# A change to a kernel

A Trainium2 kernel in raw Bass. Each change is traced through the code before it is run; then its result is given, and at the end why.

## The inputs

From the reference program:

~~~python
D_MODEL = 1024
BATCH = 1
SEQ = 512
DEPTH = 1
N_META = 16
SSM_WIDTH = D_MODEL // 2
SSM_GROUP = 16
SSM_GROUPS = SSM_WIDTH // SSM_GROUP
SSM_STATE = 64
MLSTM_WIDTH = D_MODEL // 2
MLSTM_HEADS = 4
MLSTM_HEAD_DIM = MLSTM_WIDTH // MLSTM_HEADS
MLSTM_CHUNK = 64
QK_CONV = 4
FFN_DIM = 2816
FFN_CONV = 3
NORM_EPS = 1e-6
PAD_LOG_INPUT_GATE = -1e4
IN_WIDTHS = (SSM_WIDTH, MLSTM_WIDTH, MLSTM_WIDTH, MLSTM_WIDTH, MLSTM_WIDTH, MLSTM_HEADS, MLSTM_HEADS, D_MODEL, D_MODEL)
IN_SPLITS = tuple(int(s) for s in np.cumsum(IN_WIDTHS)[:-1])
N_IN = int(sum(IN_WIDTHS))
HEAD_DIM = 64
N_HEADS = D_MODEL // HEAD_DIM
N_MOBA = N_HEADS // 4
N_FOX = (N_HEADS - N_MOBA) // 2
N_DIL = N_HEADS - N_MOBA - N_FOX
N_ALIBI = N_MOBA + N_DIL
MOBA_BLOCK = 256
MOBA_TOPK = 3
MOBA_QCHUNK = 32
FOX_QBLOCK = 128
DIL_PAIRS = ((128, 1), (512, 4), (2048, 16))
DIL_BLOCK = 128
D_FF = 4 * D_MODEL
QKV_COLS = 3 * D_MODEL
FOX_GATE_COLS = N_FOX * HEAD_DIM
W_MOBA = N_MOBA * HEAD_DIM
EPS = 1e-6
def setup_inputs(seed=0):
    out = dict(first_inputs(seed))
    for name, value in second_inputs(seed + 1).items():
        if name != "x":
            out[name + "_2"] = value
    return out
def setup_inputs(seed=0):
    import zlib
    import numpy as np
    out = dict(_drawn_inputs(seed))
    spreads = {}
    factors = {'g_mix_post': 3.292,
     'ssm_lambda_re': 8.0,
     'b_qk_conv': 4.444,
     'g_head_norm': 3.896,
     'g_ffn_pre': 3.214,
     'g_ffn_post': 4.757,
     'b_ffn_conv': 4.746,
     'attn_norm_2': 5.109,
     'b_forget_2': 3.489,
     'q_gain_2': 8.0,
     'k_gain_2': 8.0,
     'out_gain_2': 6.346,
     'mlp_norm_2': 4.356}
    for name, (base, spread) in spreads.items():
        noise = np.random.default_rng([zlib.crc32(name.encode()), seed]).standard_normal(out[name].shape)
        drawn = base * np.exp(spread * noise) if base else spread * noise
        out[name] = __import__('jax').numpy.asarray(drawn.astype(out[name].dtype))
    for name, factor in factors.items():
        out[name] = (out[name] * factor).astype(out[name].dtype)
    return out
~~~

## The kernel

This version passes the check below. Parts that the changes do not touch are left out, as marked.

~~~python
import math
from contextlib import contextmanager
import concourse.bass as bass
import numpy as np
from concourse import mybir
P = 128
D_MODEL = 1024
KT = D_MODEL // P
SEQ, META = 512, 16
T1 = SEQ + META
HALF = T1 // 2
SSM_W, SSM_GROUP, SSM_STATE = 512, 16, 64
PAIRS = SSM_W // SSM_GROUP // 2
CT = SSM_W // P
STEP = 4
CHUNKS = T1 // STEP
SEG = CHUNKS // 2
HEADS1 = 4
FFN_TILES = 2816 // P
HEADS2, HD = 16, 64
N_MOBA, N_FOX = 4, 6
EPS = 1e-6
NEG = -1e30
LOOK = 2
RING = 4
PRE, POST = (0, 2, 4, 5), (1, 3)
# ... lines 27 to 32 stand in the diff
VT_AFTER, VT_BANK = 15, (6, 6, 4, 6)
CONV_LAG = 5
U_U, U_GATES, U_Q, U_K, U_V, U_O, U_GA = 0, 4, 5, 9, 13, 17, 21
U_GLU = U_GA + 16
U_MERGE = U_GLU + 2
U_OUT = U_MERGE + KT
U_FFN = U_OUT + KT
FFN_CHUNKS = (8, 8, 6)
U_V2 = U_FFN + 2 * FFN_TILES + 3 * KT
# ... lines 42 to 48 left out
_COLS = [("g_mix_pre", 8), ("g_mix_post", 8), ("g_ffn_pre", 8), ("g_ffn_post", 8), ("b_qk", 8), ("w_qk", 32),
         ("g_head", 4), ("ssm_d", 4), ("attn_norm", 8), ("mlp_norm", 8), ("out_gain", 8), ("q_gain", 8),
         ("k_gain", 8), ("ffn_conv", 4 * FFN_TILES), ("lam_re", PAIRS), ("lam_im", PAIRS), ("log_dt", PAIRS),
# ... lines 52 to 65 left out
    def do(self, ins, sem=None):
        sem = sem or self.steps
        ins.then_inc(sem, 1)
        self.n[sem.name] = self.n.get(sem.name, 0) + 1
        self.last = (sem, self.value(sem))
    def fence(self):
        if self.last is not None:
            self.eng.wait_ge(*self.last)
    @contextmanager
    def loop(self, trips, per_trip):
        before = dict(self.n)
# ... lines 77 to 81 left out
        for sem, k in per_trip.items():
# ... lines 83 to 90 left out
def build(nc, w_units, x_t, cols_in, consts_in, sel_in, ssm_b_in, ssm_c_in, alibi_in, dil_in, out):
# ... lines 92 to 94 left out
    def fixed(name, shape, dt=fp32):
        t = nc.alloc_sbuf_tensor_at(name, [P] + shape, dt, offset=place[0])
        place[0] += (4 * math.prod(shape) + 31) // 32 * 32
        return t
    def region(size):
        at = place[0]
        place[0] += size
        return at
    def at(name, shape, where, dt=fp32):
        return nc.alloc_sbuf_tensor_at(name, [P] + shape, dt, offset=where)
# ... lines 105 to 115 left out
    consts = fixed("consts", [5, P])
    ident, ones, blk64, mask_st, mask_qk = (consts[:, j, :] for j in range(5))
    sel = fixed("sel", [4, P])
    cols = fixed("cols", [N_COLS])
    small = fixed("small", [500])
# ... lines 121 to 123 left out
    R = region(16 * T1 * 4 + 3 * 4 * T1 * 4)
# ... lines 125 to 130 left out
    b_t = [at(f"b_tmp{j}", [PAIRS * 32], Z2 + 2048 * j) for j in range(4)]
    b_raw = at("b_raw", [2, PAIRS * 32], Z2 + 8512)
# ... lines 133 to 135 left out
    ysum = at("y_sum", [KT, T1], Z2)
    u = at("u", [CT, 4, CHUNKS], Zu)
    ya = at("y_a", [CT, T1], Zu)
    Wm = at("w_mlstm", [1360], Zu)
    num = at("num", [T1], Zu + 5440)
    b_pow = [at("b_pow0", [2, PAIRS * 32], Zv), at("b_pow1", [2, PAIRS * 32], Zv + 4096),
             at("b_pow2", [2, PAIRS * 32], Z2 + 12608), at("b_pow3", [2, PAIRS * 32], Z2 + 8512)]
    vs = at("v_tok", [5, 512], Zv)
    eye32 = at("eye32", [32], Zv + 8192)
# ... lines 145 to 150 stand in the diff
    c_t = [at(f"c_tmp{j}", [PAIRS * 32], R + 49536 + 2048 * j) for j in range(4)]
    G = at("gates", [2 * KT, T1], R)
    og = at("o_gate", [HEADS1, T1], R + 16 * T1 * 4)
    yahi = at("ya_hi", [CT, T1], R + 20 * T1 * 4, f32r)
    yalo = at("ya_lo", [CT, T1], R + 24 * T1 * 4, f32r)
    fahi = at("ffn_hi", [KT, SEQ], R, f32r)
    falo = at("ffn_lo", [KT, SEQ], R + 16384, f32r)
    gp = [at(f"gate_pad{j}", [T1 + 2], R + 32768 + 2144 * j) for j in range(2)]
    cg = [at(f"gate_conv{j}", [SEQ], R + 37056 + 2048 * j) for j in range(2)]
    tup = [at(f"up{j}", [SEQ], R + 41152 + 2048 * j) for j in range(2)]
    ctmp = at("conv_tmp", [SEQ], R + 45312)
    V = at("v2_tok", [4, D_MODEL], R)
    sgf = at("fox_gate", [3, SEQ], R + 16384)
    qa = [at(f"q_aug{j}", [2, SEQ], R + 22528 + 8192 * j) for j in range(2)]
    ka = [at(f"k_aug{j}", [2, SEQ], R + 22528 + 4096 + 8192 * j) for j in range(2)]
    qr = [at(f"qk_raw{j}", [SEQ], R + 38912 + 2048 * j) for j in range(2)]
    Pb = [at(f"probs{j}", [3, SEQ], R + 43008 + 6144 * j) for j in range(2)]
    vT2 = [at(f"v2T{j}", [SEQ], R + 43008 + 2048 * j) for j in range(2)]
    qtmp = at("qk_tmp", [SEQ], R + 55296)
# ... lines 170 to 175 left out
    mahi = at("mlp_hi", [KT, SEQ], R, f32r)
    malo = at("mlp_lo", [KT, SEQ], R + 16384, f32r)
    rl = [at(f"relu{j}", [SEQ], R + 32768 + 2048 * j) for j in range(2)]
    r2 = [at(f"relu_sq{j}", [SEQ], R + 36864 + 2048 * j) for j in range(2)]
    ot = [at(f"out_tile{j}", [SEQ], R + 40960 + 2048 * j) for j in range(2)]
    PS = nc.alloc_psum_tensor("ps", [P, 8, 512], fp32)
    sems = {}
    def sem(name):
        if name not in sems:
            sems[name] = nc.alloc_semaphore(name)
        return sems[name]
# ... lines 187 to 189 left out
    act_steps, dve_steps, pool_steps = sem("act_steps"), sem("dve_steps"), sem("pool_steps")
    SLOTS = ("t", "f", "s", "c", "e1", "e2", "th", "k", "ca", "rho", "dt", "phi", "cm1", "sphi", "den", "em1", "cphi",
             "r", "nr", "ni", "r2", "p2r", "p2i", "ar", "r4", "zr", "zi", "p4r", "p4i")
    def sm(name):
        j = PAIRS * SLOTS.index("ni" if name == "ai" else name)
        return small[:, j:j + PAIRS]
    r2c = small[:, 0:20]
    nm, rsum, rinv = (small[:, 32 + 8 * j:40 + 8 * j] for j in range(3))
    gms, gy, gtmp = (small[:, 64 + 16 * j:76 + 16 * j] for j in range(3))
    def col(name, j=0, n=1, p0=0, p1=P):
        return cols[p0:p1, COL[name] + j:COL[name] + j + n]
    def pair(slot):
        return PS[:, 2 * slot:2 * slot + 2, 0:HALF]
    def two(t):
        return t.rearrange("p (a b) -> p a b", a=2)
    def f32(t):
        return t.bitcast(fp32)
    S_OFF = [0, 528, 928, 1200, 1344]
    S_LEN = [T1 - P * j for j in range(5)]
    QB = [(0, 0), (2, 0), (0, 128), (1, 0)]
    block = nc.Block()
    with block as block:
# ... lines 212 to 220 stand in the diff
                             if not isinstance(r, int) else w_units[r + s]).then_inc(raw_in[j], 16)
            trips = (UNITS - RING) // RING
            with sp.Fori(0, trips) as i:
                for j in range(RING):
                    load(RING + j, i * RING, j)
            for n in range(RING + trips * RING, UNITS):
                load(n, 0, n % RING)
            for m in range(KT):
                sp.wait_ge(sem("out_ready"), m + 1)
                sp.dma_start(out[:, m * SEQ:(m + 1) * SEQ], ot[m % 2][:, :]).then_inc(sem(f"out_done{m % 2}"), 16)
            for j in range(2):
                sp.wait_ge(sem(f"out_done{j}"), 16 * KT // 2)
        @block.scalar
        def _(act):
# ... lines 235 to 243 left out
            def squares(norm, src, first_wait):
                for m in range(KT):
# ... lines 246 to 249 left out
                    else:
                        if m >= 3:
                            act.wait_ge(sem("sq_added"), 6 * POST.index(norm) + m - 2)
                        A.do(dn.activation(sq[m % 2][:, 0:src(m).shape[-1]], src(m), ACT.Square), sem("sq_ready"))
            def tile_square(norm, m, src):
                if m == 0 and norm:
                    act.wait_ge(sem("rs_ready"), norm)
                if m >= 2:
                    act.wait_ge(sem("tile_summed"), (KT - 1) * PRE.index(norm) + m - 1)
                A.do(dn.activation(sq[m % 2][:, 0:src.shape[-1]], src, ACT.Square), sem("tile_sq"))
# ... lines 260 to 289 stand in the diff
                A.do(dn.activation(acc[0:4, :], acc[0:4, :], ACT.Identity, bias=col("b_f", 0, 1, 0, 4)), sem("gate_z"))
                act.wait_ge(sem("gate_abs"), 1)
                A.do(dn.activation(sq[1][0:4, :], sq[1][0:4, :], ACT.Exp))
                A.fence()
                A.do(dn.activation(sq[1][0:4, :], sq[1][0:4, :], ACT.Ln, bias=1.0), sem("gate_ln"))
            def chunk_tokens(t):
                act.wait_ge(evacuated, t + 1)
                for g in range(4):
                    for s in range(STEP):
                        A.do(dn.activation(u[32 * s:32 * s + 32, t, g, :], sq[t % 2][32 * g:32 * g + 32, s:T1:STEP], ACT.Copy),
                             sem("u_ready") if g == 3 and s == STEP - 1 else None)
            def conv_taps(m):
# ... lines 302 to 308 left out
                A.do(dn.activation(cv[m % 2][:, :], src, ACT.Identity, bias=col("b_qk", m), scale=col("w_qk", 24 + m)))
                for k in range(1, 4):
                    if k == 3:
                        act.wait_ge(sem("tap_added"), 3 * m + 1)
                    A.do(dn.activation(sq[k % 2][:, 0:T1 - k], src[:, 0:T1 - k], ACT.Identity,
                                       scale=col("w_qk", 8 * (3 - k) + m)), sem("tap_ready"))
            def mlstm_weights(h):
# ... lines 316 to 320 left out
                A.do(dn.activation(two(sq[1][:, :]), PS[:, 6:8, 0:HALF], ACT.Exp, scale=-2.0), sem("bc_done"))
# ... lines 322 to 340 left out
                A.do(dn.activation(two(acc[:, :]), PS[:, 6:8, 0:HALF], ACT.Square), sem("densq_ready"))
                A.do(dn.activation(two(num[:, :]), PS[:, 4:6, 0:HALF], ACT.Copy))
                A.do(dn.activation(two(sq[0][:, :]), PS[:, 4:6, 0:HALF], ACT.Square), sem("numsq_ready"))
            def mlstm_out(h):
                act.wait_ge(sem("z_ready"), h + 1)
                A.do(dn.activation(sq[1][:, :], acc[:, :], ACT.Abs_reciprocal_sqrt), sem("sd_ready"))
                act.wait_ge(sem("yb_pre"), h + 1)
                A.do(dn.activation(ybhi[:, h, :], num[:, :], ACT.Copy), sem("yb_hi"))
            for n in range(U_GLU):
# ... lines 350 to 355 stand in the diff
                    gate_rows()
                if n in B_AFTER:
                    ri = B_AFTER.index(n)
                    for s in range(STEP):
                        act.wait_ge(sem("bt_mm"), ri * STEP + s + 1)
                        if ri == 0 and s == 0:
                            act.wait_ge(sem("lam_dve"), 2)
                        q = slice(32 * (STEP - 1 - s), 32 * (STEP - s))
                        for g in range(4):
                            A.do(dn.activation(bT[q, ri, :, g, :],
                                               PS[32 * g:32 * g + 32, 4 + s, :].rearrange("p (a b) -> p a b", a=CT),
                                               ACT.Copy), sem("bt_copied") if g == 3 else None)
                if 0 <= n - U_Q - CONV_LAG <= 2 * HEADS1:
                    m = n - U_Q - CONV_LAG
                    if m < 2 * HEADS1:
                        conv_taps(m)
                    if m:
                        act.wait_ge(sem("tap_added"), 3 * m)
                        A.do(dn.activation(qk[:, m - 1, :], cv[(m - 1) % 2][:, :], ACT.Silu), sem("qk_ready"))
# ... lines 375 to 378 left out
                if n == K_AFTER:
                    act.wait_ge(sem("kz"), 1)
                    act.wait_ge(sem("k_mm"), 1)
                    for s in range(STEP):
                        for g in range(4):
                            k = 32 * (STEP - s)
# ... lines 385 to 387 left out
                if n in Y_AFTER:
                    t = Y_AFTER.index(n)
                    act.wait_ge(sem("y_mm"), t + 1)
                    for g in range(4):
                        for s in range(STEP):
                            c0 = CHUNKS * (g % 2)
                            A.do(dn.activation(ya[32 * g:32 * g + 32, t, s:T1:STEP],
                                               PS[32 * s:32 * s + 32, 4 + g // 2, c0:c0 + CHUNKS], ACT.Gelu_apprx_tanh),
                                 sem("ya_ready") if g == 3 and s == STEP - 1 else None)
# ... lines 397 to 430 left out
            act.dma_start(x[:, :, :], x_t.rearrange("p (a b) -> p a b", a=KT)).then_inc(sem("x_again"), 16)
# ... lines 432 to 437 left out
            A.do(dn.activation(small[:, 481:482], small[:, 490:491], ACT.Abs_reciprocal_sqrt))
# ... lines 439 to 443 left out
            for m in range(KT):
                act.wait_ge(sem("x1_ready"), m + 1)
                A.do(dn.activation(hhi[:, m, :], x[:, m, :], ACT.Identity, scale=col("g_ffn_pre", m)), sem("h2_hi"))
                tile_square(2, m, x[:, m, :])
# ... lines 448 to 461 left out
            for tiles in FFN_CHUNKS:
# ... lines 463 to 470 left out
                if f0 == FFN_TILES:
                    A.fence()
                    A.do(dn.activation(small[:, 481:482], small[:, 490:491], ACT.Abs_reciprocal_sqrt))
# ... lines 474 to 480 left out
            for m in range(KT):
                act.wait_ge(sem("x2_ready"), m + 1)
                A.do(dn.activation(hhi[:, m, 0:SEQ], x[:, m, META:T1], ACT.Identity, scale=col("attn_norm", m)), sem("h3_hi"))
                tile_square(4, m, x[:, m, META:T1])
# ... lines 485 to 500 left out
            A.do(dn.activation(fox[0][0:N_FOX, :], fox[0][0:N_FOX, :], ACT.Identity,
                               bias=col("b_forget", 0, 1, 0, N_FOX)), sem("fox_z"))
# ... lines 503 to 511 left out
            def qk_rsqrt(i, w):
                act.wait_ge(sem("qms_ready"), 2 * i + w + 1)
                A.do(dn.activation((acc, rows)[w][:, 0:SEQ], sq[w][:, 0:SEQ], ACT.Abs_reciprocal_sqrt), sem("qrs_ready"))
# ... lines 515 to 538 left out
            def group_rsqrt(n, g0, g1):
                act.wait_ge(sem("gms_ready"), n)
                A.do(dn.activation(gy[:, 4 * g0:4 * g1], gms[:, 4 * g0:4 * g1], ACT.Abs_reciprocal_sqrt), sem("grs_ready"))
# ... lines 542 to 570 left out
            for m in range(KT):
# ... lines 572 to 575 left out
                else:
                    A.do(dn.activation(hhi[:, m, 0:SEQ], PS[:, 2 + m % 6, :], ACT.Identity, scale=col("out_gain", m)),
# ... lines 578 to 580 left out
            for m in range(KT):
# ... lines 582 to 584 left out
                A.do(dn.activation(hhi[:, m, 0:SEQ], x[:, m, META:T1], ACT.Identity, scale=col("mlp_norm", m)), sem("h4_hi"))
                tile_square(5, m, x[:, m, META:T1])
# ... lines 587 to 613 left out
        def _(dve):
            Dv = Order(dve, dve_steps)
            v = nc.vector
            M, A_, S_ = ALU.mult, ALU.add, ALU.subtract
# ... lines 618 to 622 left out
            def tt(o, a, b, op, s=None):
                Dv.do(v.tensor_tensor(o, a, b, op), s)
            def ts(o, a, s1, s2, op0, op1=None, s=None):
                if op1 is None:
                    Dv.do(v.tensor_scalar(o, a, s1, None, op0), s)
                else:
                    Dv.do(v.tensor_scalar(o, a, s1, s2, op0, op1), s)
            def stt(o, a, sc, b, op0, op1, s=None):
                Dv.do(v.scalar_tensor_tensor(out=o, in0=a, scalar=sc, in1=b, op0=op0, op1=op1), s)
            def rstd(norm, n):
# ... lines 633 to 636 left out
                ts(shape(rs), sums, 1.0 / D_MODEL, EPS, M, A_, sem("ms_ready"))
# ... lines 638 to 640 left out
            def newton(ms, y, tmp, dst, s=None):
                stt(tmp, y, -0.5, y, M, M)
                Dv.fence()
                tt(tmp, tmp, ms, M)
                Dv.fence()
                stt(dst, tmp, 1.5, y, A_, M, s)
            def seq(*ops):
                for op in ops:
                    Dv.fence()
# ... lines 650 to 678 stand in the diff
                tt(sm("cm1"), sm("s"), sm("s"), M)
                stt(sm("sphi"), sm("s"), 2.0, sm("c"), M, M)
                tt(sm("den"), lr, lr, M)
                tt(sm("e1"), li, li, M)
                seq(lambda: Dv.do(v.reciprocal(sm("e2"), sm("e2"))))
                ts(sm("cm1"), sm("cm1"), -2.0, None, M)
                tt(sm("den"), sm("den"), sm("e1"), A_)
            def discretise_2():
                seq(lambda: stt(sm("em1"), sm("th"), 2.0, sm("e2"), M, M))
                ts(sm("cphi"), sm("cm1"), 1.0, None, A_)
                Dv.do(v.reciprocal(sm("den"), sm("den")))
                seq(lambda: ts(sm("r"), sm("em1"), 1.0, None, A_))
                tt(sm("nr"), sm("em1"), sm("cphi"), M)
                seq(lambda: tt(sm("nr"), sm("nr"), sm("cm1"), A_))
                tt(sm("ni"), sm("r"), sm("sphi"), M)
                tt(sm("r2"), sm("r"), sm("r"), M)
                tt(sm("p2r"), sm("sphi"), sm("sphi"), M)
                tt(sm("e1"), sm("cphi"), sm("cphi"), M)
                stt(sm("p2i"), sm("sphi"), 2.0, sm("cphi"), M, M)
            def discretise_3():
                seq(lambda: ts(sm("ar"), sm("nr"), 1.0, None, A_))
                tt(sm("p2r"), sm("e1"), sm("p2r"), S_)
                tt(sm("r4"), sm("r2"), sm("r2"), M)
                tt(sm("e2"), sm("nr"), lr, M)
                tt(sm("th"), sm("ni"), li, M)
                tt(sm("s"), sm("ni"), lr, M)
                tt(sm("c"), sm("nr"), li, M)
                seq(lambda: tt(sm("zr"), sm("e2"), sm("th"), A_))
                tt(sm("zi"), sm("s"), sm("c"), S_)
                Dv.fence()
                tt(sm("e1"), sm("p2r"), sm("p2r"), M)
                tt(sm("e2"), sm("p2i"), sm("p2i"), M)
                stt(sm("p4i"), sm("p2r"), 2.0, sm("p2i"), M, M)
                seq(lambda: tt(sm("zr"), sm("zr"), sm("den"), M))
                tt(sm("zi"), sm("zi"), sm("den"), M)
                tt(sm("p4r"), sm("e1"), sm("e2"), S_, sem("lam_dve"))
            for m in range(KT):
                dve.wait_ge(sem("h1_hi"), m + 1)
# ... lines 717 to 730 stand in the diff
            for t in range(CT):
                ts(dmat[:, t, :], eye32[:, :], col("ssm_d", t), 0.0, M, A_, sem("d_ready"))
            def wide(name):
                return sm(name).unsqueeze(2).to_broadcast([P, PAIRS, 32])
            def b_step(j):
                if j == 0:
                    dve.wait_ge(sem("ssm_b_in"), 16)
                src = b_raw if j == 0 else b_pow[j - 1]
                cr, ci = (wide("zr"), wide("zi")) if j == 0 else (wide("ar"), wide("ai"))
                sr, si = (src[:, k, :].rearrange("p (a b) -> p a b", b=32) for k in range(2))
                t3 = [t[:, :].rearrange("p (a b) -> p a b", b=32) for t in b_t]
                Dv.fence()
                tt(t3[0], sr, cr, M)
                tt(t3[1], si, ci, M)
                tt(t3[2], sr, ci, M)
                tt(t3[3], si, cr, M)
                Dv.fence()
                tt(b_pow[j][:, 0, :], b_t[0][:, :], b_t[1][:, :], S_)
                tt(b_pow[j][:, 1, :], b_t[2][:, :], b_t[3][:, :], A_, sem("b_ready"))
            def gate_rows():
                lf, ii = sq[1][0:4, :], sq[0][0:4, :]
                dve.wait_ge(sem("gate_z"), 1)
                stt(sq[1][0:4, :], acc[0:4, :], -1.0, acc[0:4, :], M, ALU.min, sem("gate_abs"))
                ts(ii, ii, col("b_i", 0, 1, 0, 4), None, A_)
                dve.wait_ge(sem("gate_ln"), 1)
                Dv.fence()
                stt(lf, acc[0:4, :], 0.0, lf, ALU.min, S_)
# ... lines 758 to 760 left out
                tt(ii, ii, acc[0:4, :], S_)
# ... lines 762 to 766 left out
                ts(lf, lf, 0.0, None, ALU.max)
                Dv.fence()
                tt(rows[0:4, :], acc[0:4, :], lf, S_)
# ... lines 770 to 772 left out
            def rotate(t, sg):
                m0, m1, m2, m3 = (t_[:, :, :] for t_ in rot)
                pr, pi = (ph[:, k, 4 * t:4 * t + 4, :] for k in range(2))
# ... lines 776 to 778 left out
                if sg == 0:
                    dve.wait_ge(sem("e_mm"), t + 1)
                    if t == 0:
                        dve.wait_ge(sem("ssm_tables"), 2)
# ... lines 783 to 787 left out
                tt(m0, er, pr, M)
                tt(m1, ei, pi, M)
                tt(m2, ei, pr, M)
                tt(m3, er, pi, M, sem("e_used") if sg else None)
                Dv.fence()
                tt(m0, m0, m1, A_)
                tt(m2, m2, m3, S_)
# ... lines 795 to 801 left out
                tt(m1, m0, pr, M)
                tt(m3, m2, pi, M)
                Dv.fence()
                tt(X[:, 0, :, 1 + c0:1 + c0 + SEG], m1, m3, S_)
                Dv.fence()
                tt(m1, m0, pi, M)
                tt(m3, m2, pr, M)
                Dv.fence()
                tt(X[:, 1, :, 1 + c0:1 + c0 + SEG], m1, m3, A_, sem("x_ready") if sg else None)
            def mlstm_probs(h):
# ... lines 812 to 814 left out
                stt(two(Wm[:, 0:T1]), PS[:, 6:8, 0:HALF], sc, two(Wm[:, 0:T1]), M, M)
                for j, (bank, c) in {1: (5, 0), 2: (4, 0), 3: (4, 272), 4: (4, 416)}.items():
                    k = min(P, S_LEN[j])
                    w = Wm[0:k, S_OFF[j]:S_OFF[j] + S_LEN[j]]
                    stt(w, PS[0:k, bank, c:c + S_LEN[j]], sc, w, M, M, sem("p_ready") if j == 4 else None)
            def mlstm_den(h):
# ... lines 821 to 824 left out
                ts(acc[:, :], acc[:, :], EPS, 1e-36, M, A_)
            def mlstm_out(h):
                dve.wait_ge(sem("ss_mm"), h + 1)
                Dv.fence()
                stt(two(acc[:, :]), PS[:, 4:6, 0:HALF], 1.0 / P, two(acc[:, :]), M, A_, sem("z_ready"))
# ... lines 830 to 836 left out
                stt(num[:, :], num[:, :], col("g_head", h), og[:, h, :], M, M, sem("yb_pre"))
                dve.wait_ge(sem("yb_hi"), h + 1)
                tt(yblo[:, h, :], num[:, :], f32(ybhi[:, h, :]), S_, sem("yb_lo"))
            for n in range(U_GLU):
                if n - 1 in E_AFTER:
                    rotate(E_AFTER.index(n - 1), 1)
# ... lines 843 to 856 left out
                    tt(two(qk[:, n - U_Q, :]), pair(s), two(rs[:, :]), M, evacuated)
                elif n < U_O:
                    j = n - U_V
                    if j == 2:
                        Dv.fence()
                    if j == 3:
                        dve.wait_ge(sem("vt_mm"), 1)
                    tt(two(vT[j][:, :]), pair(s), two(rs[:, :]), M, evacuated)
                elif n < U_GA:
# ... lines 866 to 873 stand in the diff
                    rotate(E_AFTER.index(n), 0)
                if U_O <= n < U_GA:
                    j = n - U_O
                    dve.wait_ge(sem("ya_hi"), j + 1)
                    tt(yalo[:, j, :], ya[:, j, :], f32(yahi[:, j, :]), S_, sem("ya_lo"))
                if n >= U_GA - 1:
                    h, k = divmod(n - (U_GA - 1), 4)
                    if h < HEADS1:
                        (lambda h: None, mlstm_probs, mlstm_den, mlstm_out)[k](h)
# ... lines 883 to 892 left out
            for m in range(CT):
                dve.wait_ge(sem("ya2_hi"), m + 1)
                tt(yalo[:, m, :], ya[:, m, :], f32(yahi[:, m, :]), S_, sem("ya2_lo"))
# ... lines 896 to 899 left out
            with Dv.loop(2, {lo_ready: 4, evacuated: 4, sem("mg_pre"): 4, sem("mg_lo"): 4, dve_steps: 4}) as i:
                for j in range(4):
# ... lines 902 to 911 left out
                    tt(hlo[one].rearrange("p a b -> p (a b)"), sq[j % 2][:, :],
                       f32(hhi[one].rearrange("p a b -> p (a b)")), S_, sem("mg_lo"))
# ... lines 914 to 919 left out
            def residual(norm, gain, n, c0, ready, hi, lo, pre):
                rstd(norm, n)
                for m in range(KT + 1):
                    if m < KT:
# ... lines 924 to 926 left out
                        else:
                            dve.wait_ge(sem("y_scaled"), (KT - OWN_SCALED) * POST.index(norm) + m - OWN_SCALED + 1)
                        stt(x[:, m, c0:T1], ysum[:, m, 0:n], col(gain, m), x[:, m, c0:T1], M, A_, sem(ready))
                    if m:
                        dve.wait_ge(sem(hi), m)
                        stt(hlo[:, m - 1, 0:n], x[:, m - 1, c0:T1], col(pre, m - 1), f32(hhi[:, m - 1, 0:n]), M, S_, sem(lo))
# ... lines 933 to 940 left out
            def ffn_lo(f, rf, fl, rfl):
                dve.wait_ge(sem("fa_hi"), rf + (f + 1))
                pick = (slice(None), slice(fl, fl + 1) if isinstance(rfl, int) else bass.ds(rfl + fl, 1), slice(None))
                tt(falo[pick].rearrange("p a b -> p (a b)"), tup[f % 2][:, :],
                   f32(fahi[pick].rearrange("p a b -> p (a b)")), S_, sem("fa_lo"))
# ... lines 946 to 964 left out
            for c, tiles in enumerate(FFN_CHUNKS):
# ... lines 966 to 999 left out
            stt(fl_, fz, -1.0, fz, M, ALU.min, sem("fox_abs"))
            dve.wait_ge(sem("fox_ln"), 1)
            stt(fl_, fz, 0.0, fl_, ALU.min, S_)
# ... lines 1003 to 1005 left out
            ts(fz, fz, -1.0, None, M, None, sem("fox_ready"))
# ... lines 1007 to 1017 left out
            def qk_ms(i, w):
                n = U_QK2 + 2 * i + w
                dve.wait_ge(sem("qstat_mm"), 2 * i + w + 1)
                ts(sq[w][:, 0:SEQ], PS[:, n % 2, :], (1.0, 1.0 / HD)[w], (HD * EPS, EPS)[w], M, A_, sem("qms_ready"))
            def qk_norm(i, w):
# ... lines 1023 to 1029 left out
                for hh in range(2):
                    a = slice(64 * hh, 64 * hh + 64)
                    g = cols[a, COL[("q_gain", "k_gain")[w]] + i:COL[("q_gain", "k_gain")[w]] + i + 1]
                    stt(dst[0:64, hh, :], qr[w][a, :], g, sq[w][a, 0:SEQ], M, M, sem("aug_ready"))
# ... lines 1034 to 1043 left out
            def weigh(i, hh):
# ... lines 1045 to 1047 left out
                for t in range(4):
# ... lines 1049 to 1051 left out
                    Dv.do(v.tensor_tensor_reduce(out=Pb[hh][:, bank, c:c + w], in0=Pb[hh][:, bank, c:c + w],
                                                 in1=dil[:, 1, P * (3 - t):SEQ], scale=1.0, scalar=0.0, op0=M, op1=A_,
# ... lines 1054 to 1058 left out
            def attn_out(i, hh):
# ... lines 1060 to 1062 left out
                Dv.do(v.reciprocal(rinv[:, 4 * hh:4 * hh + 4], rsum[:, 4 * hh:4 * hh + 4]))
# ... lines 1064 to 1067 left out
            def group_ms(g0, g1):
                dve.wait_ge(sem("group_sq"), 4 * g1)
                for g in range(g0, g1):
                    a, b = GROUPS[g]
                    c = gms[:, 4 * g:4 * g + 4]
                    ts(c, c, 1.0 / (b - a), EPS, M, A_, sem("gms_ready"))
# ... lines 1074 to 1119 left out
            for t in range(4):
                ts(yq[:, t, a:b], yq[:, t, a:b], gms[:, 8 + t:9 + t], 0.0, M, A_, sem("dil_scaled"))
            for m in range(KT):
                dve.wait_ge(sem("yt_mm"), m + 1)
                src = PS[:, 2 + m % 6, :]
                if m in FOX_TILES:
                    dve.wait_ge(sem("sgf_ready"), 3)
                    stt(qr[m % 2][:, :], src, col("out_gain", m), sgf[:, m - FOX_TILES[0], :], M, M, sem("yfox_pre"))
                    dve.wait_ge(sem("y2_hi"), m + 1)
                    tt(hlo[:, m, 0:SEQ], qr[m % 2][:, :], f32(hhi[:, m, 0:SEQ]), S_, sem("y2_lo"))
                else:
                    dve.wait_ge(sem("y2_hi"), m + 1)
                    stt(hlo[:, m, 0:SEQ], src, col("out_gain", m), f32(hhi[:, m, 0:SEQ]), M, S_, sem("y2_lo"))
# ... lines 1133 to 1137 left out
            for m in range(KT):
                dve.wait_ge(sem("h4_hi"), m + 1)
                stt(hlo[:, m, 0:SEQ], x[:, m, META:T1], col("mlp_norm", m), f32(hhi[:, m, 0:SEQ]), M, S_, sem("h4_lo"))
            def mlp_up(s, r, f, rf, fl):
# ... lines 1142 to 1146 left out
                stt(r2[p][:, :], PS[:, s % 2, :], 0.0, rl[p][:, :], ALU.max, M, evacuated)
                dve.wait_ge(sem("ma_hi"), rf + (f + 1))
                tt(malo[:, fl, :], r2[p][:, :], f32(mahi[:, fl, :]), S_, sem("ma_lo"))
# ... lines 1150 to 1182 left out
        def _(pool):
            Po = Order(pool, pool_steps)
            g = nc.gpsimd
            g_ts = g.tensor_scalar
            M, A_, S_ = ALU.mult, ALU.add, ALU.subtract
            def tt(o, a, b, op, s=None):
                Po.do(g.tensor_tensor(o, a, b, op), s)
            def post_norm(norm, n):
                for m in range(1, KT - 1):
                    pool.wait_ge(sem("sq_ready"), KT * POST.index(norm) + m + 1)
                    Po.fence()
                    tt(acc[:, 0:n], acc[:, 0:n], sq[m % 2][:, 0:n], A_, sem("sq_added"))
                pool.wait_ge(sem("rs_ready"), norm + 1)
                for m in range(OWN_SCALED, KT):
                    tt(ysum[:, m, 0:n], ysum[:, m, 0:n], rs[:, 0:n], M, sem("y_scaled"))
            pool.wait_ge(sem("lam_dve"), 2)
            pr, pi = ph[:, 0, :, :], ph[:, 1, :, :]
            Po.do(g.tensor_copy(pr[:, :, 0:1], sm("p4r").unsqueeze(2)))
            Po.do(g.tensor_copy(pi[:, :, 0:1], sm("p4i").unsqueeze(2)))
            m = 1
            while m < SEG:
                k = min(m, SEG - m)
                br, bi = (q[:, :, m - 1:m].to_broadcast([P, PAIRS, k]) for q in (pr, pi))
                t4 = [t[:, 0:PAIRS * k].rearrange("p (a b) -> p a b", a=PAIRS) for t in c_t]
                Po.fence()
                tt(t4[0], pr[:, :, 0:k], br, M)
                tt(t4[1], pi[:, :, 0:k], bi, M)
                tt(t4[2], pr[:, :, 0:k], bi, M)
                tt(t4[3], pi[:, :, 0:k], br, M)
                Po.fence()
                tt(pr[:, :, m:m + k], t4[0], t4[1], S_)
                tt(pi[:, :, m:m + k], t4[2], t4[3], A_)
# ... lines 1215 to 1221 stand in the diff
                t3 = [t[:, :].rearrange("p (a b) -> p a b", b=32) for t in c_t]
                Po.fence()
                tt(t3[0], cr, wr, M)
                tt(t3[1], cn, wi, M)
                tt(t3[2], cn, wr, M)
                tt(t3[3], cr, wi, M)
                Po.fence()
                tt(c_pow[:, 0, :, j + 1, :], t3[0], t3[1], A_)
                tt(c_pow[:, 1, :, j + 1, :], t3[2], t3[3], S_, sem("ssm_tables") if j == STEP - 1 else None)
            pool.wait_ge(sem("bt_mm"), 2 * STEP)
            Po.do(g.memset(kblk[:, :, :, :], 0.0), sem("kz"))
            for m in range(2 * HEADS1):
                for k in range(1, 4):
                    pool.wait_ge(sem("tap_ready"), 3 * m + k)
                    Po.fence()
                    tt(cv[m % 2][:, k:T1], cv[m % 2][:, k:T1], sq[k % 2][:, 0:T1 - k], A_, sem("tap_added"))
                if m == 4:
                    pool.wait_ge(sem("k_mm"), 1)
                    Po.do(g.memset(vs[:, 4, :], 0.0), sem("vz"))
            pool.wait_ge(sem("ya_lo"), CT)
            Po.do(g.memset(Wm[:, S_OFF[4]:S_OFF[4] + 16], 0.0))
            for h in range(HEADS1):
# ... lines 1244 to 1246 left out
                Po.fence()
# ... lines 1248 to 1252 left out
            for tiles in FFN_CHUNKS:
                for q in range(tiles):
                    src, dst = gp[f % 2], cg[f % 2]
                    w = [col("ffn_conv", 4 * f + k) for k in range(4)]
# ... lines 1257 to 1259 left out
                    Po.do(g.tensor_scalar(dst[:, :], src[:, META:META + SEQ], w[0], w[3], M, A_))
                    for k in (1, 2):
                        Po.fence()
                        Po.do(g.tensor_scalar(ctmp[:, :], src[:, META + k:META + k + SEQ], w[k], 0.0, M, A_))
                        Po.fence()
# ... lines 1265 to 1282 left out
            for g in range(2):
                a, b = GROUPS[g]
                for t in range(4):
                    Po.do(g_ts(yq[:, t, a:b], yq[:, t, a:b], gms[:, 4 * g + t:4 * g + t + 1], 0.0, M, A_), sem("yn_ready"))
        @block.tensor
        def _(pe):
            mm = nc.tensor.matmul
            def unit(s, r, xhi, xlo, outs, ready=None, base=0, blocks=None, last_of_unit=True, after=None):
                blocks = blocks or [(k, k) for k in range(KT)]
                for b, (kw, kx) in enumerate(blocks):
# ... lines 1293 to 1295 left out
                    for a, (wt, xt) in enumerate(((whi, xhi), (whi, xlo), (wlo, xhi))):
# ... lines 1297 to 1315 left out
            def post_stat(norm, n):
                pe.wait_ge(sem("sq_added"), 6 * (POST.index(norm) + 1))
                column_sums(n, acc, True, False)
                pe.wait_ge(sem("sq_ready"), KT * (POST.index(norm) + 1))
                column_sums(n, sq[1], False, True).then_inc(sem("stat_mm"), 1)
            def tile_sum(norm, n, m):
                pe.wait_ge(sem("tile_sq"), KT * PRE.index(norm) + m + 1)
                column_sums(n, sq[m % 2], m == 0, m == KT - 1).then_inc(sem("tile_summed" if m < KT - 1 else "stat_mm"), 1)
            def b_transposes(ri):
                pe.wait_ge(sem("b_ready"), STEP)
                if ri == 0:
                    pe.wait_ge(sem("ms_ready"), 1)
                for s in range(STEP):
# ... lines 1329 to 1333 left out
            def gate_transposes():
                pe.wait_ge(sem("bt_copied"), 2 * STEP)
# ... lines 1336 to 1340 left out
            def ssm_in(t):
# ... lines 1342 to 1344 left out
                else:
                    pe.wait_ge(sem("k_ready"), STEP)
# ... lines 1347 to 1354 left out
            def ssm_kernel():
                pe.wait_ge(sem("ssm_tables"), 2)
                pe.wait_ge(sem("d_ready"), CT)
                pe.wait_ge(sem("e_used"), 1)
                for t in range(CT):
                    for g in range(4):
# ... lines 1361 to 1364 left out
                        for ri in range(2):
                            ins = mm(PS[q, 4, P * t:P * t + P], b_pow[0][:, ri, c],
                                     c_pow[:, ri, 4 * t + g, 0:STEP, :].rearrange("p s c -> p (s c)"), start=False,
                                     stop=(ri == 1), skip_group_check=True, tile_position=(0, 32 * g))
                ins.then_inc(sem("k_mm"), 1)
            def ssm_out(t):
# ... lines 1371 to 1375 left out
                for g in range(4):
                    y = PS[:, 4 + g // 2, CHUNKS * (g % 2):CHUNKS * (g % 2) + CHUNKS]
                    mm(y, kblk[:, t, g, :], u[:, t, g, :], start=True, stop=False)
                    for ri in range(2):
                        ins = mm(y, c_pow[:, ri, 4 * t + g, 1:STEP + 1, :].rearrange("p s c -> p (s c)"), X[:, ri, g, 0:CHUNKS], start=False, stop=(ri == 1))
# ... lines 1381 to 1393 left out
            def mlstm_broadcast(h):
                pe.wait_ge(sem("sel_in"), 16)
# ... lines 1396 to 1399 left out
                for p0, b in ((0, 4), (32, 6)):
                    for k in range(2):
                        ins = mm(PS[:, b + k, 0:HALF], sel[p0:p0 + 4, h, :], rows[p0:p0 + 4, HALF * k:HALF * k + HALF],
# ... lines 1403 to 1431 left out
            pe.wait_ge(sem("consts_in"), 16)
            for n in range(U_GLU):
# ... lines 1434 to 1438 left out
                if n in B_AFTER:
                    b_transposes(B_AFTER.index(n))
# ... lines 1441 to 1444 left out
                if n in Y_AFTER:
                    ssm_out(Y_AFTER.index(n))
                if n in E_AFTER:
                    ssm_in(E_AFTER.index(n))
# ... lines 1449 to 1499 left out
            for c, tiles in enumerate(FFN_CHUNKS):
# ... lines 1501 to 1635 left out
def kernel(x, meta_tokens, g_mix_pre, g_mix_post, w_in, b_gates, ssm_lambda_re, ssm_lambda_im, ssm_b_re, ssm_b_im,
# ... lines 1637 to 1678 left out
    x_t = np.ascontiguousarray(tokens.T.reshape(KT, P, T1).transpose(1, 0, 2)).reshape(P, KT * T1)
# ... lines 1680 to 1685 left out
    def pairs(a):
        return np.asarray(a).reshape(PAIRS, P).T
    parts = {
# ... lines 1689 to 1696 left out
        "log_dt": pairs(np.repeat(np.asarray(ssm_log_dt)[0][:, None], SSM_STATE, 1)),
# ... lines 1698 to 1702 left out
    consts = np.concatenate([p == f, np.ones((P, P)), p // HD == f // HD, np.where(p > f, NEG, 0.0),
                             np.where(f > p, NEG, 0.0)], 1).astype(np.float32)
    sel = np.zeros((36, HEADS1, P), np.float32)
    for h in range(HEADS1):
        sel[h, h] = sel[32 + h, h] = 1.0
# ... lines 1708 to 1718 left out
    def diagonal(re, im):
        t = np.zeros((2, SSM_STATE, 2, PAIRS, 2, SSM_GROUP), np.float32)
        for k, a in enumerate((re, im)):
            for g in range(2):
                t[g, :, k, :, g, :] = a.reshape(PAIRS, 2, SSM_STATE, SSM_GROUP)[:, g].transpose(1, 0, 2)
# ... lines 1724 to 1726 left out
    arrays = {"w_units": w_units, "x_t": x_t, "cols": cols, "consts": consts, "sel": sel.reshape(36, -1),
# ... lines 1728 to 1735 left out
~~~

## The check

Each version is built for the chip and then run in the instruction-level simulator with its race detector on. The run must end, and the outputs must be finite and agree with the reference within bounds. A version can fail by a data race, a semaphore race, a deadlock, NaN or inf, wrong values, a read of memory that it has not written, or a refusal by the build. The simulator fills memory that was never written with NaN and refuses most reads of bytes that still belong to an earlier tile.

## Change 1, to the kernel above

~~~diff
--- before.py
+++ after.py
@@ -27,6 +27,7 @@
 OWN_SCALED = 2
 GROUPS = ((0, 256), (256, 640), (640, 1024))
 FOX_TILES = (2, 3, 4)
+X_PARTS = (0, 1, 2, 4, 6, 8)
 B_AFTER, GATE_AFTER, K_AFTER = (5, 6), 7, 9
 E_AFTER, Y_AFTER = (8, 10, 12, 14), (11, 13, 15, 16)
 BANK_DONE = (3, 2, 3, 4)
@@ -145,6 +146,7 @@
     dmat = at("d_diag", [CT, 32], Zv + 8320)
     c_pow = at("c_pow", [2, PAIRS, STEP + 1, 32], R)
     bT = at("b_T", [2, CT, 4, P], R + 20480)
+    c_raw = at("c_raw", [2, PAIRS * 32], R + 20480)
     ph = at("phase", [2, PAIRS, SEG], R + 36864)
     rot = [at(f"rot{j}", [4, SEG], R + 45312 + 1056 * j) for j in range(4)]
     xst = [at(f"x_state{j}", [2, 4, CHUNKS + 1], R + 49536 + 4256 * j) for j in range(2)]
@@ -212,9 +214,15 @@
         @block.sync
         def _(sp):
             sp.dma_start(cols[:, :], cols_in).then_inc(sem("cols_in"), 16)
-            sp.dma_start(consts[:, :, :], consts_in.rearrange("p (a b) -> p a b", a=5)).then_inc(sem("consts_in"), 16)
             for n in range(RING):
                 sp.dma_start(raw[:, n, :], w_units[n]).then_inc(raw_in[n], 16)
+                if n == 0:
+                    sp.dma_start(consts[:, :, :], consts_in.rearrange("p (a b) -> p a b", a=5)).then_inc(sem("consts_in"), 16)
+                if n == 1:
+                    sp.dma_start(b_raw[:, :, :], ssm_b_in.rearrange("p (a b) -> p a b", a=2)).then_inc(sem("ssm_b_in"), 16)
+                if n == 2:
+                    sp.dma_start(c_raw[:, :, :], ssm_c_in.rearrange("p (a b) -> p a b", a=2)).then_inc(sem("ssm_c_in"), 16)
+            sp.dma_start(sel[0:36, :, :], sel_in.rearrange("p (a b) -> p a b", a=4)).then_inc(sem("sel_in"), 16)
             def load(s, r, j):
                 sp.wait_ge(lo_ready, r + (s - RING + 1))
                 sp.dma_start(raw[:, j, :], w_units[bass.ds(r + s, 1), :, :].rearrange("a p c -> p (a c)")
@@ -260,30 +268,28 @@
             def rsqrt(norm, n):
                 act.wait_ge(sem("ms_ready"), norm + 1)
                 A.do(dn.activation(acc[:, 0:n], rs[:, 0:n], ACT.Abs_reciprocal_sqrt), sem("rsqrt_ready"))
-            for j in range(4):
-                act.dma_start(x[:, 2 * j:2 * j + 2, :],
-                              x_t[:, 2 * j * T1:(2 * j + 2) * T1].rearrange("p (a b) -> p a b", a=2)
+            for j, m0 in enumerate(X_PARTS[:-1]):
+                m1 = X_PARTS[j + 1]
+                act.dma_start(x[:, m0:m1, :], x_t[:, m0 * T1:m1 * T1].rearrange("p (a b) -> p a b", a=m1 - m0)
                               ).then_inc(sem(f"x_in{j}"), 16)
-            act.dma_start(b_raw[:, :, :], ssm_b_in.rearrange("p (a b) -> p a b", a=2)).then_inc(sem("ssm_b_in"), 16)
-            act.dma_start(c_pow[:, :, :, 0, :], ssm_c_in.rearrange("p (a b c) -> p a b c", a=2, c=32)).then_inc(sem("ssm_c_in"), 16)
-            act.dma_start(sel[0:36, :, :], sel_in.rearrange("p (a b) -> p a b", a=4)).then_inc(sem("sel_in"), 16)
-            act.wait_ge(sem("cols_in"), 16)
-            A.do(dn.activation(sm("t"), col("log_dt", 0, PAIRS), ACT.Tanh, scale=1.0 / 16), sem("lam_act"))
+            def step_sizes():
+                A.do(dn.activation(sm("t"), col("log_dt", 0, PAIRS), ACT.Tanh, scale=1.0 / 16), sem("lam_act"))
             def phase_functions():
                 act.wait_ge(sem("lam_dve"), 1)
                 A.do(dn.activation(sm("s"), sm("f"), ACT.Sin, scale=0.5))
                 A.do(dn.activation(sm("c"), sm("ca"), ACT.Sin))
                 A.do(dn.activation(sm("th"), sm("rho"), ACT.Tanh, scale=0.5), sem("lam_act"))
             act.wait_ge(sem("eps_set"), 1)
+            A.do(dn.activation(small[:, 481:482], small[:, 490:491], ACT.Abs_reciprocal_sqrt))
+            act.wait_ge(sem("cols_in"), 16)
             for m in range(KT):
-                act.wait_ge(sem(f"x_in{m // 2}"), 16)
+                if m in X_PARTS:
+                    act.wait_ge(sem(f"x_in{X_PARTS.index(m)}"), 16)
                 A.do(dn.activation(hhi[:, m, :], x[:, m, :], ACT.Identity, scale=col("g_mix_pre", m)), sem("h1_hi"))
-                tile_square(0, m, x[:, m, :])
                 if m == 0:
                     split_hi(0)
-                if m == 1:
-                    phase_functions()
-                if m == 3:
+                tile_square(0, m, x[:, m, :])
+                if m == 5:
                     split_hi(1)
             def gate_rows():
                 act.wait_ge(evacuated, U_GATES + 1)
@@ -350,6 +356,9 @@
                 split_hi(n + LOOK)
                 if n == 0:
                     rsqrt(0, T1)
+                    step_sizes()
+                if n == 1:
+                    phase_functions()
                 if n < U_GATES:
                     chunk_tokens(n)
                 if n == U_GATES:
@@ -650,29 +659,30 @@
                     op()
             Dv.do(v.memset(small[:, 490:491], EPS), sem("eps_set"))
             lr, li = col("lam_re", 0, PAIRS), col("lam_im", 0, PAIRS)
-            dve.wait_ge(sem("lam_act"), 1)
             MAGIC, C1 = 1.5 * 2.0 ** 23, 6.28125
             C2 = float(np.float32(np.float64(2 * math.pi) - C1))
             C2 = float(np.frombuffer((np.float32(C2).view(np.uint32) & np.uint32(0xFFFFF000)).tobytes(), np.float32)[0])
             C3 = 2 * math.pi - C1 - C2
-            ts(sm("e1"), sm("t"), 1.0, None, A_)
-            ts(sm("e2"), sm("t"), -1.0, 1.0, M, A_)
-            seq(lambda: Dv.do(v.reciprocal(sm("e2"), sm("e2"))),
-                lambda: tt(sm("e1"), sm("e1"), sm("e2"), M),
-                lambda: tt(sm("e1"), sm("e1"), sm("e1"), M),
-                lambda: tt(sm("e1"), sm("e1"), sm("e1"), M),
-                lambda: tt(sm("dt"), sm("e1"), sm("e1"), M),
-                lambda: tt(sm("rho"), lr, sm("dt"), M),
-                lambda: tt(sm("phi"), li, sm("dt"), M),
-                lambda: ts(sm("k"), sm("phi"), 1.0 / (2 * math.pi), None, M),
-                lambda: ts(sm("k"), sm("k"), MAGIC, None, A_),
-                lambda: ts(sm("k"), sm("k"), MAGIC, None, S_),
-                lambda: stt(sm("f"), sm("k"), -C1, sm("phi"), M, A_),
-                lambda: stt(sm("f"), sm("k"), -C2, sm("f"), M, A_),
-                lambda: stt(sm("f"), sm("k"), -C3, sm("f"), M, A_),
-                lambda: ts(sm("f"), sm("f"), math.pi, -math.pi, ALU.min, ALU.max),
-                lambda: stt(sm("ca"), sm("f"), -1.0, sm("f"), M, ALU.max),
-                lambda: ts(sm("ca"), sm("ca"), -0.5, math.pi / 2, M, A_, sem("lam_dve")))
+            def step_sizes():
+                dve.wait_ge(sem("lam_act"), 1)
+                ts(sm("e1"), sm("t"), 1.0, None, A_)
+                ts(sm("e2"), sm("t"), -1.0, 1.0, M, A_)
+                seq(lambda: Dv.do(v.reciprocal(sm("e2"), sm("e2"))),
+                    lambda: tt(sm("e1"), sm("e1"), sm("e2"), M),
+                    lambda: tt(sm("e1"), sm("e1"), sm("e1"), M),
+                    lambda: tt(sm("e1"), sm("e1"), sm("e1"), M),
+                    lambda: tt(sm("dt"), sm("e1"), sm("e1"), M),
+                    lambda: tt(sm("rho"), lr, sm("dt"), M),
+                    lambda: tt(sm("phi"), li, sm("dt"), M),
+                    lambda: ts(sm("k"), sm("phi"), 1.0 / (2 * math.pi), None, M),
+                    lambda: ts(sm("k"), sm("k"), MAGIC, None, A_),
+                    lambda: ts(sm("k"), sm("k"), MAGIC, None, S_),
+                    lambda: stt(sm("f"), sm("k"), -C1, sm("phi"), M, A_),
+                    lambda: stt(sm("f"), sm("k"), -C2, sm("f"), M, A_),
+                    lambda: stt(sm("f"), sm("k"), -C3, sm("f"), M, A_),
+                    lambda: ts(sm("f"), sm("f"), math.pi, -math.pi, ALU.min, ALU.max),
+                    lambda: stt(sm("ca"), sm("f"), -1.0, sm("f"), M, ALU.max),
+                    lambda: ts(sm("ca"), sm("ca"), -0.5, math.pi / 2, M, A_, sem("lam_dve")))
             def discretise_1():
                 dve.wait_ge(sem("lam_act"), 2)
                 ts(sm("e2"), sm("th"), -1.0, 1.0, M, A_)
@@ -717,14 +727,8 @@
                 stt(hlo[:, m, :], x[:, m, :], col("g_mix_pre", m), f32(hhi[:, m, :]), M, S_, sem("h1_lo"))
                 if m == 0:
                     split_lo(0)
-                if m == 2:
-                    discretise_1()
-                if m == 4:
-                    discretise_2()
                 if m == 5:
                     split_lo(1)
-                if m == 6:
-                    discretise_3()
             dve.wait_ge(sem("consts_in"), 16)
             Dv.do(v.tensor_reduce(eye32[:, :], ident.rearrange("p (g c) -> p c g", g=4), AX.X, A_))
             Dv.fence()
@@ -866,8 +870,15 @@
                     tt(two(og[:, n - U_O, :]), pair(s), two(rs[:, :]), M, evacuated)
                 else:
                     tt(two(G[:, n - U_GA, :]), pair(s), two(rs[:, :]), M, evacuated)
-                if n < 4:
-                    b_step(n)
+                if n == 0:
+                    step_sizes()
+                if n == 1:
+                    discretise_1()
+                    discretise_2()
+                    discretise_3()
+                    b_step(0)
+                if 2 <= n <= STEP:
+                    b_step(n - 1)
                 if n == U_GATES:
                     gate_rows()
                 if n in E_AFTER:
@@ -1215,7 +1226,9 @@
                 m += k
             pool.wait_ge(sem("ssm_c_in"), 16)
             Po.fence()
-            Po.do(g.tensor_scalar(c_pow[:, 1, :, 0, :], c_pow[:, 1, :, 0, :], -1.0, None, M), sem("ssm_tables"))
+            cre, cim = (c_raw[:, k, :].rearrange("p (a b) -> p a b", b=32) for k in range(2))
+            Po.do(g.tensor_scalar(c_pow[:, 0, :, 0, :], cre, 1.0, None, M))
+            Po.do(g.tensor_scalar(c_pow[:, 1, :, 0, :], cim, -1.0, None, M), sem("ssm_tables"))
             wr, wi = (sm(k).unsqueeze(2).to_broadcast([P, PAIRS, 32]) for k in ("ar", "ai"))
             for j in range(STEP):
                 cr, cn = (c_pow[:, k, :, j, :] for k in range(2))
~~~

### Trace

1. Hunks in order.
   - `X_PARTS` is a new constant with five parts.
   - `c_raw`, `[2, 512]` fp32, is placed at `R + 20480`, the same offset as `bT`.
   - The sync queue now issues `consts`, `b_raw`, `c_raw` and `sel` between and after the first `raw` loads, with semaphores `consts_in`, `ssm_b_in`, `ssm_c_in`, `sel_in`.
   - The ScalarE queue loads `x` in five DMAs, `x_in0..4`, and loses the `b_raw`, `c_pow` and `sel` DMAs. The Tanh becomes `step_sizes()`, a dummy rsqrt is added, and `split_hi` moves.
   - The ScalarE unit loop calls `step_sizes` at n=0 and `phase_functions` at n=1.
   - VectorE wraps its step-size chain in `step_sizes` and drops the discretise calls from the m loop.
   - The VectorE unit loop runs `step_sizes` at 0, discretise 1 to 3 and `b_step(0)` at 1, and `b_step(n - 1)` at 2 to 4.
   - GpSimd makes `c_pow[:, k, :, 0, :]` out of `c_raw` with two tensor_scalars.

2. `X_PARTS`: parts start at 0, 1, 2, 4, 6 and the last ends at 8. ScalarE tests `if m in X_PARTS`. m=0 waits `x_in0`, m=1 `x_in1`, m=2 `x_in2` (tiles 2,3), m=4 `x_in3`, m=6 `x_in4` (tiles 6,7). VectorE reads `x[:, m, :]` after `h1_hi` reaches m+1, which follows the same wait on ScalarE. Each part has its own semaphore, so no partial counts mix. Every tile is covered.

3. Could the moved chain lock? ScalarE n=0: `rsqrt(0, T1)` needs `ms_ready` 1, then Tanh raises `lam_act` to 1, then `chunk_tokens(0)` needs `evacuated` 1. VectorE evacuates unit 0 before its `step_sizes`, which needs `lam_act` 1 and raises `lam_dve` to 1. ScalarE n=1: `phase_functions` needs `lam_dve` 1 and raises `lam_act` to 2. VectorE n=1 evacuates, then `discretise_1` waits `lam_act` 2 and `discretise_3` raises `lam_dve` to 2. Each wait is met by something earlier on the other engine; `split_hi`'s body is left out, but its unit index runs ahead as before. No cycle in the printed lines.

4. `b_step` count: n=1 gives j=0, n=2,3,4 give j=1,2,3, so `b_ready` reaches 4 at n=4. TensorE waits `b_ready` STEP=4 at `B_AFTER` n=5. `ar` and `ai` (slot `ni`) come out of `discretise_1..3`, before `b_step(0)`, whose first fence follows them. `b_step(0)` still waits `ssm_b_in` 16. Met.

5. Is `cols` read early? ScalarE's `cols_in` wait now stands before the m loop, so the first `g_mix_pre` scale is guarded. The dummy rsqrt ahead of it reads `small[:, 490:491]` after `eps_set` 1 and writes column 481, outside the 29 slots of 16 (0 to 463). The VectorE chain that reads `lr`, `li` sits behind `lam_act`, which sits behind `cols_in`. Fine.

6. GpSimd operands. `cre` and `cim` are SBUF fp32 views of 16x32, and the outputs are `[16, 32]` slices of `c_pow`. Legal. The first tensor_scalar has no semaphore argument, so it counts on `pool_steps`; the second counts on `ssm_tables`. The next `Po.fence()` waits only for the last of these. Is the first one's output complete? Each Q7 core takes instructions in order and handles its own 16 partitions, and the later read is in the same partitions; the last instruction's semaphore needs every core done with it. Ordered. `ssm_tables` still totals 2, one here and one at j=3, which `ssm_kernel` and `rotate` wait for.

7. `c_raw` bytes. 2 x 512 x 4 = 4096, so `R+20480` to `R+24576`. `bT` is 2x4x4x128x4 = 16384 bytes, `R+20480` to `R+36864`; its ri=0 half is the first 8192 bytes. All of `c_raw` lies inside `bT[:, 0]`. `c_pow` ends at R+20480, so it does not meet `c_raw`; `ph` begins at R+36864. The overlap with `bT` is the one to order.

8. Who writes `bT`? ScalarE at n=5: `act.wait_ge(sem("bt_mm"), ri * STEP + s + 1)`, and for ri=0, s=0 also `act.wait_ge(sem("lam_dve"), 2)`, then activations into `bT[q, ri, :, g, :]`. For s=0, q is 96:128; over s all 128 partitions are written.

9. Is that write ordered after GpSimd's read of `c_raw`? GpSimd reads after `lam_dve` 2, after the doubling loop, after `ssm_c_in` 16. Its signal for the reads is `ssm_tables` 1. Printed waits on `ssm_tables` are in `rotate` at t=0 (VectorE, n=8, value 2) and `ssm_kernel`. Both come after n=5. `lam_dve` 2 is what starts GpSimd, not what ends it. `bt_mm` comes from TensorE, whose printed waits in `b_transposes` are `b_ready` 4 and `ms_ready` 1, both VectorE increments. VectorE's b_steps wait on `ssm_b_in` only.

10. Could another path carry it? ScalarE's first printed wait on GpSimd is `tap_added` in `conv_taps`, at m=0, n = U_Q + 5 = 10. `chunk_tokens` and `gate_rows` wait on `evacuated` and `gate_abs`, VectorE increments. GpSimd's `pool.wait_ge(sem("bt_mm"), 2 * STEP)` before `kblk` is the opposite direction and later. Lines 1329 to 1333 inside `b_transposes` and some unit-loop lines are left out; in the old version `bT` shared nothing with GpSimd's table input, so nothing printed suggests a wait there.

11. `ssm_c_in`, the semaphore of the DMA into `c_raw`, is waited for only by GpSimd.

12. Is the distance in time large? GpSimd's loop takes m = 1, 2, 4, 8, 16, 32, 64 up to SEG=66: seven trips of six operations with two fences each, up to 16x32 elements, all after `lam_dve` 2 at VectorE n=1. ScalarE reaches `bT` about four units later. A long chain against a short gap, so the write may really land before the read, and nothing forbids it.

13. Remaining moves: `b_raw` and `sel` keep their semaphores and waits (`ssm_b_in`; `sel_in` in `mlstm_broadcast`), and `consts_in` is waited for by TensorE and VectorE.

14. Weighing: the handshakes, counts and operands hold. The fault is the overlay: ScalarE's `bT` activations at n=5 overwrite `c_raw` with no edge from GpSimd's read. Wrong C tables could follow, but the unordered pair is met first. The forecast is a data race; the residual chance of passing is an unseen wait on GpSimd.

Verdict before the run: it fails with a data race (chance of passing: 14 in 100).

### Result

The version failed with a data race.

~~~text
RaceCondition: Single-core race (core 0)
WRITE(b_T_90) without proper synchronization with prior op READ(c_raw_91) which is Pool instruction #50, but this WRITE is only synchronized with Pool instructions through #4.
Prior Instruction I-4926 :  PL TensorScalarPtr wait:S[pool_steps]>=44 out=[dt.float32@c_pow_89_set:[[5120, 128], [160, 16], [1, 32]]] in=[dt.float32@c_raw_91_set:[[1024, 128], [1, 512]], 1] op0=AluOpType.mult reverse0=False op1=AluOpType.bypass reverse1=False apply_transpose=False is_tensor_scalar_addr=False is_scalar_tensor_tensor=False is_tensor_tensor_scan=False negate_second_output=False  update:S[pool_steps]++1
Current Instruction I-367 : ACT Activation wait:S[lam_dve]>=2 out=[dt.float32@b_T_90_set+393216:[[4096, 32], [512, 4], [1, 128]]] in=[dt.float32@ps_set+2048:[[4096, 32], [1, 512]], 0, 1, 0] func=ActivationFunctionType.Copy  update:S[act_steps]++1
~~~

## Trying a fix

Step 9 found this fault: the message's WRITE(b_T_90), after lam_dve>=2, has no edge from Pool instruction #50's READ(c_raw_91). A repair must make ScalarE wait for `ssm_tables` 1, raised by the next Pool operation, before its first `bT` write, which keeps the layout.

~~~diff
--- before.py
+++ after.py
@@ -370,4 +370,5 @@
                         if ri == 0 and s == 0:
                             act.wait_ge(sem("lam_dve"), 2)
+                            act.wait_ge(sem("ssm_tables"), 1)
                         q = slice(32 * (STEP - 1 - s), 32 * (STEP - s))
                         for g in range(4):
~~~

The first increment of `ssm_tables` ends both `c_raw` reads and follows `ssm_c_in`, so the loading DMA is ordered too. GpSimd needs only `lam_dve` 2 and that DMA to reach it, so no cycle forms. The second increment is ordered after the first, so the count is safe. The remaining risk is another overlap in left-out lines that this race hid; passing is likely. Chance of passing: 87 in 100.

The patched version passed the check.

The run confirms that the added wait orders the reported pair and that no cycle or further fault shows; the patched version was not run on a chip. It cures the fault and keeps all of change 1, but ScalarE's `bT` copies no longer overlap Pool's doubling loop. "A repair must make ScalarE wait" is too strong: the same wait in `b_transposes` would reach ScalarE through `bt_mm`.

## Why change 1 failed

The deciding rule is in the Trainium skill's architecture page: engines run in parallel and synchronise only through semaphores. Before the change the C input went by DMA straight into `c_pow[:, :, :, 0, :]`, and `c_pow` ends where `bT` starts, so Pool's read of the C input shared no bytes with `bT`. A chip is exposed too: an early write would put transposed B into the C tables (not run).

The trace in hindsight. The forecast was right. Steps 8 and 9 decide it: `lam_dve` 2 "is what starts GpSimd, not what ends it".

Step 10 has one false statement: "ScalarE's first printed wait on GpSimd is `tap_added` in `conv_taps`, at m=0, n = U_Q + 5 = 10". The branch `if n == K_AFTER` holds `act.wait_ge(sem("kz"), 1)`, `K_AFTER` is 9, and Pool's `kblk` memset raises `kz`. That is still after n=5, so the conclusion stands.

Steps 3 and 10 lean on left-out lines. The first result settles the doubt in step 10: no unseen wait ordered the pair. The patched version passed, so the moved chain of step 3 does not lock.

To carry over. When a new staging buffer is laid over an existing one, check that a chain of waits, direct or through another engine, orders the later write after the last read of the staged bytes; a semaphore that merely lets that reader start does not show that its read has ended.
